# A change to a kernel

A Trainium2 kernel in raw Bass. Each change is traced through the code before it is run; then its result is given, and at the end why.

## The inputs

From the reference program:

~~~python
D_MODEL = 1024
BATCH = 1
SEQ = 128
DEPTH = 4
DEC_BATCH = 1
DEC_SEQ = 128
PAST_LEN = 128
GRID_W = 64
MIXER_KINDS = ('attn', 'mlstm', 'gla')
N_MIXERS = 3
EPS = 1e-6
ATT_HEADS = 16
ATT_KV_HEADS = 4
ATT_GROUP = ATT_HEADS // ATT_KV_HEADS
HEAD_DIM = D_MODEL // ATT_HEADS
WINDOW = 128
Q_BLOCK = 128
ROPE_BASE = 10000.0
MLSTM_HEADS = 8
MLSTM_DK = D_MODEL // MLSTM_HEADS
MLSTM_DV = 2 * D_MODEL // MLSTM_HEADS
MLSTM_CHUNK = 64
CONV_W = 3
GLA_HEADS = 4
GLA_DK = D_MODEL // 2 // GLA_HEADS
GLA_DV = D_MODEL // GLA_HEADS
GLA_GATE_RANK = 16
GLA_TAU = 16.0
GLA_CHUNK = 16
N_EXPERTS = 16
N_GROUPS = 4
EXPERTS_PER_GROUP = N_EXPERTS // N_GROUPS
TOP_K = 2
D_EXPERT = D_MODEL // 2
kernel_name = 'hybrid_dit_attn_mlstm_gla_moe_step'
~~~

The reference program's inputs, by name, type and shape:

~~~text
x_prompt: float32 [1, 128, 1024]
x_sample: float32 [1, 128, 1024]
cache_k_0: float32 [1, 128, 4, 64]
cache_v_0: float32 [1, 128, 4, 64]
state_mlstm_C_1: float32 [1, 2, 8, 256, 128]
state_mlstm_n_1: float32 [1, 2, 8, 128]
state_mlstm_m_1: float32 [1, 2, 8]
state_gla_S_2: float32 [1, 2, 4, 128, 256]
cache_k_3: float32 [1, 128, 4, 64]
cache_v_3: float32 [1, 128, 4, 64]
c: float32 [1, 1024]
c_ctx: float32 [1024]
w_mod: float32 [4, 1024, 6144]
b_mod: float32 [4, 6144]
norm1_g: float32 [4, 1024]
norm2_g: float32 [4, 1024]
final_g: float32 [1024]
router_w: float32 [1024, 16]
router_b: float32 [16]
moe_wg: float32 [4, 16, 1024, 512]
moe_wu: float32 [4, 16, 1024, 512]
moe_wd: float32 [4, 16, 512, 1024]
attn0_w_qkv: float32 [1024, 1536]
attn0_sink: float32 [16]
attn0_w_o: float32 [1024, 1024]
mlstm1_w_in: float32 [1024, 6176]
mlstm1_b_gates: float32 [32]
mlstm1_conv: float32 [3, 2048]
mlstm1_norm_g: float32 [2048]
mlstm1_w_out: float32 [2048, 1024]
gla2_w_in: float32 [1024, 3072]
gla2_w_a1: float32 [2, 1024, 16]
gla2_w_a2: float32 [2, 16, 512]
gla2_b_a: float32 [2, 512]
gla2_norm_g: float32 [1024]
gla2_w_out: float32 [1024, 1024]
attn3_w_qkv: float32 [1024, 1536]
attn3_sink: float32 [16]
attn3_w_o: float32 [1024, 1024]
~~~

## The kernel

This version passes the check below. Parts that the changes do not touch are left out, as marked.

~~~python
from contextlib import ExitStack
import numpy as np
import concourse.bass as bass
from concourse import mybir
F32 = mybir.dt.float32
I32 = mybir.dt.int32
BF16 = mybir.dt.bfloat16
ALU = mybir.AluOpType
ACT = mybir.ActivationFunctionType
AX = mybir.AxisListType
P = 128
D = 1024
T = 128
N2 = 2 * T
KD = D // P
DEPTH = 4
EPS = 1e-6
HEADS, KV, HD = 16, 4, 64
MH, MDK, MDV = 8, 128, 256
GH, GDK, GDV = 4, 128, 256
NE, NG, EPG = 16, 4, 4
FE = 512
SLOTS = 64
NPAIR = NE // 2
RING = 6
# ... lines 26 to 29 left out
    cols, at = [], 0
# ... lines 31 to 77 left out
PR = {"n1": 0, "n2": 32, "fin": 64, "cc": 72, "cl": 80, "mg": 88, "gg": 104, "ba": 112,
# ... lines 79 to 86 stand in the diff
        cs = [c for m, c in MODS[g] if m == l]
        parts.append((l, cs[0], cs[-1] + 1, MODS[g].index((l, cs[0])), [v for v in (1, 4) if 2 * v in cs]))
    return parts
def mod_done(g):
# ... lines 91 to 112 stand in the diff
POS = {chunk: n for n, chunk in enumerate(CHUNKS)}
SPARE = 3
# ... lines 115 to 138 left out
SLOT, BEHIND, LOADS = plan_slots()
# ... lines 140 to 149 stand in the diff
    return 2 * m if m else 1
# ... lines 151 to 158 left out
STEP = {name: (sem, i + 1) for sem, names in STEPS.items() for i, name in enumerate(names)}
def program(nc, I, O):
    with ExitStack() as ctx:
        def sb(name, shape, dt=F32):
            return ctx.enter_context(nc.sbuf_tensor(name, shape, dt))
        sems = {}
        def S(name):
            name = STEP[name][0] if name in STEP else name
            if name not in sems:
                sems[name] = ctx.enter_context(nc.semaphore(name))
            return sems[name]
        PS = ctx.enter_context(nc.psum_tensor("PS", [P, 8, 512], F32))
        ring = sb("ring", [P, RING, 8, 512])
        CN = sb("consts", [P, NCONST])
        PRM = sb("prm", [P, NPR])
        X = sb("X", [P, KD, N2])
        HS = sb("HS", [P, 2, KD, N2])
        H, SQ = HS[:, 0], HS[:, 1]
        RS = sb("RS", [P, 2, N2])
        MC = sb("MC", [P, 2, 96])
        CS = sb("CS", [P, KD, 62])
        RW = sb("RW", [P, KD, NE])
        RB = sb("RB", [P, NE])
        SK = sb("SK", [P, 2, HEADS])
        WGT = sb("WGT", [P, 512])
        BGT = sb("BGT", [40, 2])
        M0 = sb("M0", [40, 2])
        EXI = sb("EXI", [1, 24], I32)
        IDX = sb("IDX", [P, NPAIR], I32)
        TID = sb("TID", [P, 2], BF16)
        HR = nc.dram_tensor("token_rows", (N2, D), F32).ap()
# ... lines 190 to 201 left out
        def ar(at, *shape):
            n = int(np.prod(shape))
            assert at + n <= ARN, (at, shape)
            return shaped(arena[:, at:at + n], shape)
        def sq(at, *shape):
            return shaped(SQ[:, :, :].rearrange("p a b -> p (a b)")[:, at:at + int(np.prod(shape))], shape)
        def sm(at, *shape):
            return shaped(small[:, at:at + int(np.prod(shape))], shape)
        def c_(name):
            a, b = CONST[name]
            return CN[:, a:b]
        def prm(name, n, off=0):
            return PRM[:, PR[name] + off:PR[name] + off + n]
        def bank(b, lo=0, hi=512):
            return PS[:, b, lo:hi]
        def mod_col(l, v, k, s):
            j = (v * 8 + k) * 2 + s
            return MC[:, l % 2, j:j + 1]
# ... lines 220 to 223 left out
        ident, ones = c_("ident"), c_("ones")
        BANKS = ((4, 5), (6, 7))
        XR = ar(0, 2, 1024)
        PT = ar(4096, 3, P)
        HT = ar(0, 2, 1024)
# ... lines 229 to 235 left out
        PB = ar(7168, 2, 2, SLOTS)
# ... lines 237 to 245 stand in the diff
        KC = ar(4096, 256)
# ... lines 247 to 298 left out
        WA1 = WGT[:, 0:512].rearrange("p (k n) -> p k n", k=KD)
# ... lines 300 to 304 left out
            def run(ins, sem):
                sem = STEP[sem][0] if sem in STEP else sem
                ins.then_inc(S(sem), 1)
                count[sem] = count.get(sem, 0) + 1
                eng.wait_ge(S(sem), count[sem])
# ... lines 310 to 313 left out
        def after(eng, name):
            eng.wait_ge(S(name), STEP[name][1])
# ... lines 316 to 373 left out
        def _(sp):
            def load(n):
                kind, l, c = CHUNKS[n]
                if kind == "mz":
                    return
                if n == 1:
                    sp.wait_ge(S("load_p"), 16 * 11)
                if BEHIND[n] is not None:
                    wait(sp, *used(BEHIND[n]))
                sp.dma_start(slot_view(kind, SLOT[n]), src_of(kind, l, c)).then_inc(S(f"landed{SLOT[n]}"), 16)
            n = 0
            for l in range(DEPTH):
# ... lines 386 to 388 left out
                def early():
                    if l == 1:
                        sp.wait_ge(S("l_hn"), 16)
                        sp.wait_ge(S("out"), 64)
                    if l == 2:
                        sp.wait_ge(S("g_zt"), 4)
# ... lines 395 to 405 stand in the diff
                sp.wait_ge(S("gather"), 2 * NPAIR * (l + 1))
                for s in range(2):
                    sp.dma_start(HT[:, s], HR[P * s:P * s + P]).then_inc(S("back"), 16)
                sp.wait_ge(S("table"), l + 1)
                nx = sp.value_load(EXI[0:1, 16:17], min_val=0, max_val=8)
                before = sp.value_load(EXI[0:1, 17:18], min_val=1, max_val=64)
                with sp.If(nx > 0):
                    for j in range(3):
                        wait(sp, *used(n - RING - SPARE + j))
                    with sp.Fori(0, nx) as i:
                        e = sp.value_load(EXI[0:1, bass.ds(i, 1)], min_val=0, max_val=NE - 1)
                        sp.wait_ge(S("x_down"), before + i)
                        for j, w in enumerate(("wg", "wu", "wd")):
                            sp.dma_start(slot_view(w, SLOT[n - RING - SPARE + j]), expert_weights(w, l, e, "(k p)" if w == "wd" else "(p k)")).then_inc(S(f"x_landed{j}"), 16)
                sp.wait_ge(S("x_down"), before + nx)
            sp.wait_ge(S("down"), 2 * NPAIR * DEPTH)
            sp.dma_start(FG, I["final_g"].partition_broadcast(P)).then_inc(S("load_b"), 16)
            for s, y in enumerate(("y_prompt", "y_sample")):
                sp.wait_ge(S("y_sb"), 2 * s + 2)
                sp.dma_start(O[y][0], XR[:, s]).then_inc(S("out"), 16)
            sp.wait_ge(S("out"), 16 * (4 + 6 + 2 + 2))
            for j in range(2):
                sp.wait_ge(S(f"out_C{j}"), 16 * MH)
        @block.gpsimd
        def _(pool):
            for t in (WGT[:], CS[:], BGT[:], M0[:]):
                pool.memset(t, 0.0).then_inc(S("pad"), 1)
            pool.wait_ge(S("pad"), 4)
            gates = I["mlstm1_w_in"].rearrange("(k p) n -> p k n", p=P)[:, :, 6144:6176]
            pool.dma_start(mWG, gates).then_inc(S("load_g"), 16)
            for d in range(2):
                for g in range(2):
                    at = 16 * d + 8 * g
                    pool.dma_start(BGT[32 * d:32 * d + 8, g:g + 1],
                                   I["mlstm1_b_gates"][at:at + 8].rearrange("(h o) -> h o", o=1)).then_inc(S("load_g"), 16)
                pool.dma_start(M0[32 * d:32 * d + 8, 1:2], I["state_mlstm_m_1"][0, d].rearrange("(h o) -> h o", o=1)).then_inc(S("load_g"), 16)
            pool.dma_start(RW[:], I["router_w"].rearrange("(k p) n -> p k n", p=P)).then_inc(S("load_g"), 16)
            def rows(l):
                pool.wait_ge(S("idx"), l + 1)
                pool.wait_ge(S("rows"), 32 * (l + 1))
                for p in range(1, NPAIR):
# ... lines 447 to 457 stand in the diff
            pool.wait_ge(S("x"), KD * 5)
# ... lines 459 to 465 stand in the diff
            run = serial(act)
            A = nc.scalar.activation
            def load(dst, src, sem):
                act.dma_start(dst, src).then_inc(S(sem), 16)
# ... lines 470 to 489 left out
            act.wait_ge(S("pad"), 4)
            run(A(CS[:, :, 30], prm("cc", 8), ACT.Silu), "scalar")
# ... lines 492 to 498 stand in the diff
                for k in range(KD):
# ... lines 500 to 510 stand in the diff
                load(CK[:, :, 0], I[f"cache_k_{l}"][0], "load_ck")
                load(CK[:, :, 1], I[f"cache_k_{l}"][0], "load_ck")
# ... lines 513 to 548 left out
                run(A(KDUP[:, :, 1], bank(2).rearrange("p (j n) -> p j n", j=4), ACT.Copy), "a_kd")
                query(1)
# ... lines 551 to 557 stand in the diff
                    if m + 2 < 8:
                        query(m + 2)
                heads_out(7)
            def mlstm():
# ... lines 562 to 604 left out
                def lead(hg):
                    act.wait_ge(S("l_r"), hg + 1)
                    for s in range(2):
                        for h in range(4 * hg, 4 * hg + 4):
                            run(A(mW[:, s, 0, h], mW[:, s, 0, h], ACT.Copy, scale=mR[:, s, h:h + 1]), "l_pf")
                for i in range(8):
# ... lines 611 to 617 stand in the diff
                            keys_turned(u)
# ... lines 619 to 647 left out
                def root(half):
# ... lines 649 to 679 left out
            def gla():
                after(act, "g_u")
                run(A(gU, PS[0:64, 4, 0:N2], ACT.Copy), "g_u_sb")
                def qk(m):
                    act.wait_ge(S("g_qk"), m + 1)
                    dst = (gQ if m < 4 else gK)[:, 2 * (m % 4):2 * (m % 4) + 2]
                    run(A(dst, bank(m % 4, 0, N2).rearrange("p (s t) -> p s t", s=2), ACT.Copy,
                          scale=GDK ** -0.5 if m < 4 else 1.0), "g_qk_sb")
# ... lines 688 to 704 left out
                for i in range(2 * NB):
                    d, blk, lo, hi = gla_block(i)
# ... lines 707 to 713 left out
                    if i == 1:
                        act.wait_ge(S("g_sd"), 2)
                        run(A(gSD, gSD, ACT.Exp, scale=1.0 / 16), "g_se")
# ... lines 717 to 723 stand in the diff
                    for s in range(2):
                        run(A(gJ, bank(h, GDV * s, GDV * s + GDV), ACT.Square, accum_out=gSS[:, s, h:h + 1]), "scalar")
                def root(half):
# ... lines 727 to 739 left out
                state(2, 0)
# ... lines 741 to 754 stand in the diff
                def wts(n, par, b):
                    act.wait_ge(S("turn_w"), n + 1)
                    evac(WTS[:, par, 0:N2], bank(b, 0, N2), ACT.Copy, "wts", n + 1)
                def pair(n, par, more=True, first=False):
# ... lines 759 to 764 left out
                        wts(n + 1, 1 - par, here[1])
# ... lines 766 to 771 stand in the diff
                pair(n0 + 1, 1)
# ... lines 773 to 786 left out
            for l in range(DEPTH):
# ... lines 788 to 790 left out
                affine(2 * l, l, 0)
                wait(act, "back", 32 * l)
# ... lines 793 to 799 stand in the diff
                act.wait_ge(S("yT"), 2 * c + s + 1)
                run(A(SQ[:, 0:2].rearrange("p a b -> p (a b)"), bank(4 + 2 * s + c), ACT.Square, accum_out=YSS[:, s, c:c + 1]), f"y_sq{j}")
# ... lines 802 to 804 left out
        def _(pe):
            mm, tp = pe.matmul, pe.transpose
            def group(out, pairs, sem=None, first=True, final=True):
# ... lines 808 to 822 left out
            ins.then_inc(S("prmT"), 1)
            pe.wait_ge(S("load_x"), 32)
            for b in range(4):
                for k in (2 * b, 2 * b + 1):
                    for s in range(2):
# ... lines 828 to 840 stand in the diff
            def mod_cols(g):
                n = 2 * len(MODS[g])
                pe.wait_ge(S("mod_sb"), g + 1)
                for j in range(4):
                    ins = mm(bank(7, n * j, n * j + n), MP[g][:, P * j:P * j + P], c_("fold")[:, 0:n], start=True, stop=True)
# ... lines 846 to 862 stand in the diff
            def attention(a, l):
                w = landed(pe, POS["qkv", l, 2])
# ... lines 865 to 882 left out
                def rotate(m):
                    pe.wait_ge(S("a_q_sb"), 8 * a + m + 1)
                    mm(bank(5 + m % 2, N2, N2 + T), c_("rot"), QT[:, m, T:N2], start=True, stop=True).then_inc(S("a_q"), 1)
# ... lines 886 to 941 left out
                for m in range(3, 8):
# ... lines 943 to 945 left out
# ... lines 946 to 967 stand in the diff
# ... lines 968 to 970 left out
            def out_proj(sem, base, n0, src, r, begun=0):
                for c in range(2):
                    w = landed(pe, n0 + c)
                    for m in range(4 * c, 4 * c + 4):
# ... lines 975 to 977 left out
                        group(bank(m % 4, 0, N2), list(zip(tile(w, m % 4), [src[:, k] for k in range(KD)]))[k0:], sem, first=(k0 == 0))
            def mlstm():
                pe.wait_ge(S("load_g"), 16 * 8)
# ... lines 981 to 984 left out
                ins.then_inc(S("l_gp"), 1)
# ... lines 986 to 990 left out
                def columns():
                    rows = [mRM[0:40, 0, 0:T], mRM[0:40, 0, T:N2], mEM[0:40, 0:T], mEM[0:40, T:N2], mSC[0:40, T:N2], mROW[0:40, 2, 0:T]]
# ... lines 993 to 1000 left out
                def scores(hg):
                    pe.wait_ge(S("l_qk_sb"), 16)
                    pe.wait_ge(S("l_c0"), MH)
# ... lines 1004 to 1016 left out
                for c in range(4):
                    w = landed(pe, POS["min", 1, c])
                    for m in range(4 * c, 4 * c + 4):
                        wait(pe, "l_raw", m - 3)
                        group(bank(m % 4, 0, N2), zip(tile(w, m % 4), [H[:, k] for k in range(KD)]), "l_qk")
                        if m == 0:
# ... lines 1023 to 1029 stand in the diff
                    w = landed(pe, POS["min", 1, 4 + c])
                    for s in range(2):
                        i = 2 * c + s
                        wait(pe, "l_v_sb", i - 1)
# ... lines 1034 to 1044 stand in the diff
                    for j in range(4):
# ... lines 1046 to 1052 stand in the diff
                    ins.then_inc(S("l_kt"), 1)
# ... lines 1054 to 1063 left out
                def state(h):
                    if h < 2:
                        pe.wait_ge(S("l_o_sb"), 16)
                    wait(pe, "l_c_sb", h - 3)
# ... lines 1068 to 1101 left out
                for c in range(2):
                    for r in range(2):
                        w = landed(pe, POS["mout", 1, (c, r)])
                        for m in range(4):
# ... lines 1106 to 1121 left out
                            if c == 1 and r == 1 and m == 0:
                                pe.wait_ge(S("l_c_sb"), 5)
                                for h in range(MH):
                                    ins = mm(PS[32 * (h % 4):32 * (h % 4) + 32, 4, 0:N2], c_("win")[:, 40 - h // 4:72 - h // 4], mKW[:, h].rearrange("p a b -> p (a b)"), start=(h < 4), stop=(h >= 4))
                                ins.then_inc(S("l_n"), 1)
            def gla():
# ... lines 1128 to 1131 left out
                ins.then_inc(S("g_u"), 1)
                def qk(c):
                    w = landed(pe, POS["gin", 2, c])
# ... lines 1135 to 1141 stand in the diff
                        ins = mm(bank(4 + n // 2 % 3, N2 * (n % 2), N2 * (n % 2) + N2), WA2[32 * d:32 * d + 16, P * h:P * h + P], gU[32 * d:32 * d + 16], start=True, stop=True)
# ... lines 1143 to 1151 left out
                for i in range(4):
                    if i % 2 == 0:
                        w = landed(pe, POS["gin", 2, 2 + i // 2])
                    pe.wait_ge(S("g_qk_sb"), 5 + i)
# ... lines 1156 to 1162 stand in the diff
                    wait(pe, "g_kt_sb", u)
# ... lines 1164 to 1172 left out
                for i in range(2 * NB):
                    if i % 4 == 0:
                        w = landed(pe, POS["gin", 2, 4 + i // 4])
# ... lines 1176 to 1182 stand in the diff
                        pe.wait_ge(S("g_ki"), i + 1)
# ... lines 1184 to 1193 left out
                    if i == 5:
                        turn_keys(1)
                        after(pe, "g_am0")
# ... lines 1197 to 1203 stand in the diff
                    for j in range(4):
# ... lines 1205 to 1225 left out
                pe.wait_ge(S("g_qxm"), 2)
# ... lines 1227 to 1239 stand in the diff
                    pe.wait_ge(S("g_on"), 4 * r + 4)
# ... lines 1241 to 1247 left out
                for m in range(4):
                    pe.wait_ge(S("x"), KD * 5 + m + 1)
                    group(bank(m, 0, N2), zip(tile(w, m), [gOG[:, k] for k in range(KD)]), "g_y")
# ... lines 1251 to 1269 stand in the diff
                mm(bank(5, NE, 2 * NE), c_("lt"), M[:, 1], start=True, stop=False)
                mm(bank(5, NE, 2 * NE), ones, M[:, 0], start=False, stop=True)
                mm(PS[0:1, 5, 32:48], ones[:, 0:1], M[:, 0], start=True, stop=False)
                mm(PS[0:1, 5, 32:48], ones[:, 0:1], M[:, 1], start=False, stop=True).then_inc(S("rank"), 1)
                pe.wait_ge(S("ht_sb"), 4 * (l + 1))
                def pick(out, rows, onehot, first, final):
                    return mm(out, rows, onehot, start=first, stop=final, skip_group_check=True)
                def gather(banks, sem):
                    for k in range(KD):
                        for s in range(2):
                            ins = pick(bank(banks[k // 4], P * (k % 4), P * (k % 4) + P), HT[:, s, P * k:P * k + P],
                                       PB[:, s].rearrange("p e t -> p (e t)"), s == 0, s == 1)
                        if k in (3, 7):
                            ins.then_inc(S(sem), 1)
# ... lines 1284 to 1320 left out
                def pair(n, par, i, first=False, more=True):
                    here, there = BANKS[par], BANKS[1 - par]
                    pe.wait_ge(S("xg"), 2 * n + 1)
# ... lines 1324 to 1326 left out
                    for g in range(2):
                        ws = [landed(pe, n0 + 6 * i + 2 * g + e) for e in range(2)]
# ... lines 1329 to 1334 stand in the diff
                            pe.wait_ge(S("ys"), 2 * n)
# ... lines 1336 to 1348 left out
                    if more:
# ... lines 1350 to 1361 stand in the diff
                for i in range(1, NPAIR):
# ... lines 1363 to 1407 left out
            mod_cols(0)
# ... lines 1409 to 1418 stand in the diff
                pe.wait_ge(S("x"), KD * 2 * DEPTH + k + 1)
# ... lines 1420 to 1424 left out
        def _(v):
# ... lines 1426 to 1430 left out
            run(v.tensor_copy(PRM[:, :], bank(4, 0, NPR)), "prm")
# ... lines 1432 to 1437 left out
            def mods(g):
                v.wait_ge(S("mod_cols"), g + 1)
                n = len(MODS[g])
                rows = bank(7, 0, 8 * n).rearrange("p (j c s) -> p c j s", j=4, s=2)
                for l, lo, hi, at, scales in mod_parts(g):
                    m = MC[:, l % 2].rearrange("p (c j s) -> p c j s", j=4, s=2)[:, lo:hi]
                    bias = prm("bm", 4 * (hi - lo), 48 * l + 4 * lo).rearrange("p (c j) -> p c j", j=4)
                    run(tt(m, rows[:, at:at + hi - lo], last(bias, 2), ALU.add), "mod")
                    for vec in scales:
                        mv = MC[:, l % 2, 16 * vec:16 * vec + 16].rearrange("p (k s) -> p k s", s=2)
                        run(stt(mv, mv, 1.0, last(prm({1: "n1", 4: "n2"}[vec], 8, 8 * l), 2), ALU.add, ALU.mult), "mod")
# ... lines 1449 to 1454 stand in the diff
                if n == 0:
# ... lines 1456 to 1458 left out
                for k in range(KD):
                    if n and k + 1 < KD:
                        xn(k + 1)
# ... lines 1462 to 1468 stand in the diff
                        v.wait_ge(S("sq"), KD * n + m - 1)
                        run(tt(SQ[:, 0], SQ[:, 0], SQ[:, m - 2], ALU.add), "dve")
                    v.wait_ge(S(sem), base + m // each + 1)
                    y = src(m)
                    stt(X[:, m, 0:T], y[:, 0:T], mod_col(l, vec, m, 0), X[:, m, 0:T], ALU.mult, ALU.add)
                    stt(X[:, m, T:N2], y[:, T:N2], mod_col(l, vec, m, 1), X[:, m, T:N2], ALU.mult, ALU.add).then_inc(S("x"), 1)
            def attention(a, l):
# ... lines 1476 to 1520 left out
                turned_probs(6)
# ... lines 1522 to 1528 stand in the diff
                R = [mROW[0:40, j] for j in range(4)]
                gi, gf, e, b = R
                after(v, "l_g")
                v.wait_ge(S("load_g"), 16 * 8)
# ... lines 1533 to 1539 left out
                def both(dst, src, init, op1, ones_=ones):
                    for d in range(2):
                        for s in range(2):
                            rows = slice(32 * d, 32 * d + 8)
# ... lines 1544 to 1613 left out
                def scale(half):
# ... lines 1615 to 1627 left out
                masks(3)
# ... lines 1629 to 1635 stand in the diff
                for h in range(5, MH):
# ... lines 1637 to 1641 left out
            def gla():
# ... lines 1643 to 1660 left out
                def diff(i):
                    d, blk, lo, hi = gla_block(i)
# ... lines 1663 to 1670 left out
                for i in range(2 * NB):
                    if i + 1 < 2 * NB:
                        diff(i + 1)
                    d, blk, lo, hi = gla_block(i)
# ... lines 1675 to 1703 left out
                    run(tt(g, g, gAM[:, 4 * c:4 * c + 4], ALU.add), f"g_am{c + 1}")
# ... lines 1705 to 1711 stand in the diff
                    run(v.reciprocal(gRN[:, :, 2 * half:2 * half + 2], gRT[:, :, 2 * half:2 * half + 2]), f"g_rn{half}")
# ... lines 1713 to 1724 left out
            def moe(l):
# ... lines 1726 to 1734 left out
                def beaten(at, src):
                    c = RT[:, at:at + 32 * src.shape[1]].rearrange("p (g i j) -> p g i j", g=src.shape[1], i=4)
                    rows, other = last(src, 4), src.unsqueeze(2).broadcast_to([P, src.shape[1], 4, 4])
# ... lines 1738 to 1782 left out
                def xg(n, banks):
                    for j in range(2):
                        v.wait_ge(S("gather"), 2 * n + j + 1)
                        copy(XG[:, 4 * j:4 * j + 4], bank(banks[j]).rearrange("p (k t) -> p k t", k=4), "xg", 2 * n + j + 1)
# ... lines 1787 to 1796 left out
                n0 = NPAIR * l
                for j in range(4):
# ... lines 1799 to 1805 stand in the diff
                fl, cu = RT[0:1, 832:880], RT[0:1, 880:928]
# ... lines 1807 to 1825 left out
# ... lines 1826 to 1831 stand in the diff
                weights(3, n0 + 3)
# ... lines 1833 to 1841 left out
                with v.If(nx > 0):
                    with v.Fori(0, nx) as i:
                        e = v.value_load(EXI[0:1, bass.ds(i, 1)], min_val=0, max_val=NE - 1)
                        lo = v.value_load(EXI[0:1, bass.ds(i + 8, 1)], min_val=64, max_val=192)
# ... lines 1846 to 1897 left out
    I = {k[3:]: nc.dram_tensor(k, a.shape, F32, kind="ExternalInput").ap() for k, a in arrays.items()}
# ... lines 1899 to 1902 left out
~~~

## The check

Each version is built for the chip and then run in the instruction-level simulator with its race detector on. The run must end, and the outputs must be finite and agree with the reference within bounds. A version can fail by a data race, a semaphore race, a deadlock, NaN or inf, wrong values, a read of memory that it has not written, or a refusal by the build. The simulator fills memory that was never written with NaN and refuses most reads of bytes that still belong to an earlier tile.

## Change 1, to the kernel above

~~~diff
--- before.py
+++ after.py
@@ -79,8 +79,15 @@
       "bm": 128, "conv": 320, "n0": 368}
 NPR = 384
 ORDER = [(l, c) for l in range(DEPTH) for c in range(12)]
-MODS = [ORDER[a:b] for a, b in ((0, 4), (4, 16), (16, 32), (32, 44), (44, 48))]
-GMODS = (0, 2, 4, 6, 8, 10, 12)
+MODS = [ORDER[a:b] for a, b in ((0, 4), (4, 13), (13, 16), (16, 28), (28, 31), (31, 40), (40, 43), (43, 47), (47, 48))]
+def in_mixer(l):
+    return 2 * l + 1
+def behind_mixer(l):
+    return 2 * l + 2
+def mod_group(l, c):
+    return next(g for g, group in enumerate(MODS) if (l, c) in group)
+GMODS = (1, 2, 4, 5, 6, 8, 9)
+MMODS = (1, 2, 4, 6, 8, 9, 10, 11, 12, 12, 12, 12, 12)
 def mod_parts(g):
     parts = []
     for l in sorted({l for l, c in MODS[g]}):
@@ -91,22 +98,25 @@
     return sum(1 + len(part[4]) for h in range(g + 1) for part in mod_parts(h))
 def plan_chunks():
     chunks = []
-    mod = lambda l, lo, hi: [("mod", l, c) for c in range(lo, hi)]
-    chunks += mod(0, 0, 4)
-    chunks += [("qkv", 0, 2)] + mod(0, 4, 8) + [("qkv", 0, 0)] + mod(0, 8, 12) + [("qkv", 0, 1)] + mod(1, 0, 4)
+    mod = lambda g, lo=0, hi=12: [("mod", *u) for u in MODS[g][lo:hi]]
+    chunks += mod(0)
+    chunks += [("qkv", 0, 2)] + mod(1, 0, 4) + [("qkv", 0, 0)] + mod(1, 4, 5) + [("qkv", 0, 1)] + mod(1, 5, 9)
     chunks += [("wo", 0, 0), ("wo", 0, 1)]
     for l in range(DEPTH):
         if l == 1:
             for c in range(12):
                 chunks += {4: [("c0", 1, 0)], 8: [("mz", 1, 0)]}.get(c, [])
-                chunks += [("min", 1, c)] + ([("mod", *u) for u in MODS[2][2 * c:2 * c + 2]] if c < 8 else [])
+                chunks += mod(3, 0, 1) if c == 0 else []
+                chunks += [("min", 1, c)] + mod(3, MMODS[c], MMODS[c + 1])
             chunks += [("mout", 1, (c, r)) for c in range(2) for r in range(2)]
         if l == 2:
             for c in range(6):
-                chunks += [("gin", 2, c)] + [("mod", *u) for u in MODS[3][GMODS[c]:GMODS[c + 1]]]
+                chunks += mod(5, 0, 1) if c == 0 else []
+                chunks += [("gin", 2, c)] + mod(5, GMODS[c], GMODS[c + 1])
             chunks += [("s0", 2, 0)] + [("gout", 2, c) for c in range(2)]
         if l == 3:
-            chunks += [("qkv", 3, c) for c in (2, 0, 1)] + mod(3, 8, 12) + [("wo", 3, c) for c in range(2)]
+            chunks += mod(7, 0, 1) + [("qkv", 3, c) for c in (2, 0, 1)] + mod(7, 1) + [("wo", 3, c) for c in range(2)]
+        chunks += mod(behind_mixer(l))
         chunks += [(w, l, p + NPAIR * e) for p in range(NPAIR) for w in ("wg", "wu", "wd") for e in range(2)]
     return chunks
 CHUNKS = plan_chunks()
@@ -140,10 +150,11 @@
 WARM = (4, 4, 3, 1)
 PRESUM = (1, 5, 7)
 STEPS = {
-    "tensor_step": ["prmT", "a_rotk0", "a_dup0", "l_gp", "l_g", "l_at", "l_kt", "l_n",
-                    "g_u", "g_at0", "g_at1", "a_rotk3", "a_dup3"],
-    "vector_step": ["zero_rows", "prm", "a_ropek0", "l_abs", "l_rows", "l_ac", "g_sm", "g_am0", "g_am1", "g_am2", "g_at_sb0", "g_at_sb1", "g_rn0", "g_rn1",
-                    "a_ropek3", "y_sum"],
+    "tensor_step": ["prmT", "a_rotk0", "a_dup0", "r_x0", "l_gp", "l_g", "l_at", "l_kt", "l_n", "r_x1",
+                    "g_u", "g_at0", "g_at1", "r_x2", "a_rotk3", "a_dup3", "r_x3"],
+    "vector_step": ["zero_rows", "prm", "a_ropek0", "r_w0", "r_p0", "l_abs", "l_rows", "l_ac", "r_w1", "r_p1",
+                    "g_sm", "g_am0", "g_am1", "g_am2", "g_at_sb0", "g_at_sb1", "g_rn0", "g_rn1", "r_w2", "r_p2",
+                    "a_ropek3", "r_w3", "r_p3", "y_sum"],
     "scalar_step": ["cs", "l_gp_sb", "l_rowexp", "l_n_sb", "g_u_sb", "g_se", "g_gate", "g_root0", "g_root1", "y_sq0", "y_sq1", "y_sq2", "y_sq3", "y_root"],
 }
 def turned(m):
@@ -237,9 +248,15 @@
         WB = ar(7424, 2, 2, SLOTS)
         RT = ar(7680, 1920)
         ROOM = [ring[:, r].rearrange("p a b -> p (a b)") for r in range(RING)] + [arena[:, 9608 + 4096 * e:13704 + 4096 * e] for e in range(2)] + [HS[:, :].rearrange("p a b c -> p (a b c)")]
+        RWS = [ar(2560 if l % 3 == 0 else 0, KD, 2 * NE) for l in range(DEPTH)]
+        RPT = ar(3072, N2)
+        RSH = [ar(3328 if l % 3 == 0 else 256, KD, NE) for l in range(DEPTH)]
+        RBS = sm(512, 2, NE)
         FG = ROOM[0][:, 0:D]
         YSS, YR = sm(0, 2, 2), sm(8, 2)
-        MP = [ar(8000, 512), ar(8000, 512), ar(8192, 512), sq(1536, 512), ar(8000, 512)]
+        RSF = RS[:, :, :].rearrange("p a b -> p (a b)")
+        MP = [ar(8000, 512), ar(8000, 512), RSF, ar(8192, 512), RSF, sq(1536, 512), RSF, ar(8000, 512), RSF]
+        MB = [7 if g % 2 or g == 0 else 6 for g in range(len(MODS))]
         QT = ar(0, 8, N2)
         KR = ar(2048, 2, N2)
         KDUP = ar(2560, KV, 3, T)
@@ -395,11 +412,12 @@
                     load(n)
                     load(n + 1)
                 for q in range(SPARE, SPARE + RING):
-                    if q == (7, 5, 7, 3)[l]:
+                    if q == (6, 5, 6, 3)[l]:
                         early()
+                    if q == SPARE + RING - 1:
+                        sp.wait_ge(S("ht"), 4 * (l + 1))
+                        load(n + SPARE - 1)
                     load(n + q)
-                sp.wait_ge(S("ht"), 4 * (l + 1))
-                load(n + SPARE - 1)
                 for q in range(SPARE + RING, 3 * NE):
                     load(n + q)
                 n += 3 * NE
@@ -447,11 +465,30 @@
                     pool.wait_ge(S("gather"), 2 * NPAIR * l + 2 * max(p - 1, 1))
                     pool.indirect_dma_start(HT[:, p % 2], None, HR, bass.IndirectOffsetOnAxis(IDX[:, p:p + 1], 0),
                                             bounds_check=N2 - 1, oob_is_err=False).then_inc(S(f"slot_rows{p % 2}"), 16)
+            done = [4]
+            def own(ins):
+                ins.then_inc(S("pad"), 1)
+                done[0] += 1
+                return done[0]
+            def sample_half(l):
+                n = 2 * l + 1
+                pool.wait_ge(S("root"), n + 1)
+                pool.wait_ge(S("mod"), mod_done(mod_group(l, 9)))
+                at = {}
+                def xn(k):
+                    at[k] = own(pool.tensor_tensor(H[:, k, T:N2], X[:, k, T:N2], RS[:, 1, T:N2], ALU.mult))
+                xn(0)
+                for k in range(KD):
+                    if k + 1 < KD:
+                        xn(k + 1)
+                    pool.wait_ge(S("pad"), at[k])
+                    pool.tensor_scalar(H[:, k, T:N2], H[:, k, T:N2], mod_col(l, 4, k, 1), mod_col(l, 3, k, 1), ALU.mult, ALU.add).then_inc(S("h1"), 1)
+            sample_half(0)
             rows(0)
             pool.wait_ge(S("x"), KD * 4)
+            sample_half(1)
             pool.wait_ge(S("out"), 128)
-            pool.memset(WA1, 0.0).then_inc(S("pad"), 1)
-            pool.wait_ge(S("pad"), 5)
+            pool.wait_ge(S("pad"), own(pool.memset(WA1, 0.0)))
             for d in range(2):
                 pool.dma_start(WA1[:, :, 32 * d:32 * d + 16], I["gla2_w_a1"][d].rearrange("(k p) n -> p k n", p=P)).then_inc(S("load_a"), 16)
             rows(1)
@@ -459,7 +496,9 @@
             pool.wait_ge(S("out"), 128)
             for d in range(2):
                 pool.dma_start(WA2[32 * d:32 * d + 16, :], I["gla2_w_a2"][d]).then_inc(S("load_a2"), 16)
+            sample_half(2)
             rows(2)
+            sample_half(3)
             rows(3)
         @block.scalar
         def _(act):
@@ -492,7 +531,7 @@
             run(A(CS[:, :, 31], prm("cl", 8), ACT.Silu), "cs")
             def mods(g):
                 act.wait_ge(S("mod_rows"), ORDER.index(MODS[g][-1]) + 1)
-                run(A(MP[g], bank(7), ACT.Copy), "mod_sb")
+                run(A(MP[g], bank(MB[g]), ACT.Copy), "mod_sb")
             eps1 = c_("eps")[0:1]
             def norm(n):
                 act.preload_act_table_set("natural_log_exp_and_others")
@@ -500,11 +539,11 @@
                     act.wait_ge(S("x"), KD * (n + 1) - KD + k + 1)
                     run(A(SQ[:, k], X[:, k], ACT.Square), "sq")
                 act.wait_ge(S("sumsq"), n + 1)
-                run(A(RS[:, 0], bank(7 if n else 5, 0, N2), ACT.Ln, bias=c_("eps"), scale=1.0 / D), "scalar")
+                run(A(RS[:, 0], bank(7 if n % 2 else 5, 0, N2), ACT.Ln, bias=c_("eps"), scale=1.0 / D), "scalar")
                 run(A(RS[:, 1], RS[:, 0], ACT.Exp, scale=-0.5), "root")
-            def affine(n, l, v):
-                act.wait_ge(S("mod"), mod_done(l if v == 0 else l + 1))
-                for k in range(KD):
+            def affine(n, l, v, ks=range(KD)):
+                act.wait_ge(S("mod"), mod_done(mod_group(l, 2 * v + 3)))
+                for k in ks:
                     act.wait_ge(S("xn"), KD * n + k + 1)
                     run(A(H[:, k, 0:T], H[:, k, 0:T], ACT.Identity, bias=mod_col(l, v, k, 0), scale=mod_col(l, v + 1, k, 0)), "h0")
             def attention(a, l):
@@ -551,7 +590,7 @@
                 for m in range(8):
                     probs(m)
                     if m == 7:
-                        mods(l + 1)
+                        mods(in_mixer(l))
                     turned_probs(m)
                     if m:
                         heads_out(m - 1)
@@ -611,7 +650,7 @@
                     act.wait_ge(S("l_v"), i + 1)
                     run(A(mV[:, i % 2, 512 * (i // 2):512 * (i // 2) + 512], bank(4 + i % 2), ACT.Copy), "l_v_sb")
                     if i == 7:
-                        mods(2)
+                        mods(in_mixer(1))
                     if i < 2:
                         silu(14 + i)
                         for u in range(4 * i, 4 * i + 4):
@@ -717,7 +756,7 @@
                     if i >= 6:
                         state(i - 6, i - 6)
                 run(A(gR, gR, ACT.Silu), "g_gate")
-                mods(3)
+                mods(in_mixer(2))
                 run(A(sm(636, 1)[0:1], eps1, ACT.Sqrt), "scalar")
                 def squares(h):
                     act.wait_ge(S("g_o"), h + 1)
@@ -741,14 +780,17 @@
                 state(3, 1)
             def moe(l):
                 run(A(RT[0:1, 480:481], eps1, ACT.Sigmoid), "scalar")
+                affine(2 * l + 1, l, 3, range(2))
                 act.wait_ge(S("logit"), l + 1)
                 run(A(RT[:, 256:288].rearrange("p (s e) -> p s e", s=2), PS[:, 4:6, 0:NE], ACT.Sigmoid), "score")
+                affine(2 * l + 1, l, 3, range(2, KD))
                 for b in range(4):
+                    c, s = b // 2, b % 2
                     act.wait_ge(S("ht"), 4 * l + b + 1)
-                    rows = HT[:, b // 2].rearrange("t (k p) -> t p k", k=KD)[:, 64 * (b % 2):64 * (b % 2) + 64]
-                    run(A(rows, bank(b).rearrange("t (p k) -> t p k", k=KD), ACT.Copy), "ht_sb")
-                    if b % 2:
-                        load(HR[P * (b // 2):P * (b // 2) + P], HT[:, b // 2], "rows")
+                    rows = HT[:, s].rearrange("t (k p) -> t p k", k=KD)[:, 64 * c:64 * c + 64]
+                    run(A(rows, bank(2 * s + c).rearrange("t (p k) -> t p k", k=KD), ACT.Copy), "ht_sb")
+                    if c:
+                        load(HR[P * s:P * s + P], HT[:, s], "rows")
                 def evac(dst, src, func, sem, value):
                     A(dst, src, func).then_inc(S(sem), 1)
                     act.wait_ge(S(sem), value)
@@ -766,6 +808,7 @@
                     for j in range(2):
                         act.wait_ge(S("down"), 2 * n + j + 1)
                         evac(YS[:, 512 * j:512 * j + 512], bank(here[j]), ACT.Copy, "ys", 2 * n + j + 1)
+                mods(behind_mixer(l))
                 n0 = NPAIR * l
                 wts(n0, 0, 2)
                 pair(n0, 0, first=True)
@@ -793,7 +836,6 @@
                 (lambda: attention(l // 3, l), mlstm, gla)[l % 3]()
                 act.wait_ge(S("out"), (32, 128, 160, 192)[l])
                 norm(2 * l + 1)
-                affine(2 * l + 1, l, 3)
                 moe(l)
             run(A(sm(636, 1)[0:1], eps1, ACT.Sqrt), "scalar")
             for j, (s, c) in enumerate(((0, 0), (1, 0), (0, 1), (1, 1))):
@@ -828,13 +870,16 @@
                         ins = tp(bank(b, N2 * (k % 2) + T * s, N2 * (k % 2) + T * s + T), XR[:, s, P * k:P * k + P], ident)
                 ins.then_inc(S("xT"), 1)
             after(pe, "cs")
-            def mod_rows(g, i):
+            def mod_rows(g, i, ks=range(KD)):
+                if i >= len(MODS[g]):
+                    return
                 l, c = MODS[g][i]
                 w = landed(pe, POS["mod", l, c])
-                for k in range(KD):
+                for k in ks:
                     r = 32 * (k % 4)
-                    ins = mm(PS[r:r + 32, 7, :], CS[:, k, 30 - 2 * i:62 - 2 * i], w[:, k], start=(i == 0 and k < 4), stop=(i == len(MODS[g]) - 1 and k >= 4))
-                ins.then_inc(S("mod_rows"), 1)
+                    ins = mm(PS[r:r + 32, MB[g], :], CS[:, k, 30 - 2 * i:62 - 2 * i], w[:, k], start=(i == 0 and k < 4), stop=(i == len(MODS[g]) - 1 and k >= 4))
+                if k == KD - 1:
+                    ins.then_inc(S("mod_rows"), 1)
             def mod_run(g, lo, hi):
                 for i in range(lo, hi):
                     mod_rows(g, i)
@@ -846,17 +891,17 @@
                 ins.then_inc(S("mod_cols"), 1)
             def sumsq(n):
                 if n:
-                    pe.wait_ge(S("mod"), mod_done((n + 1) // 2))
+                    pe.wait_ge(S("mod"), mod_done(n))
                 parts = (0, 6, 7) if n in PRESUM else range(KD)
                 for k in parts:
                     pe.wait_ge(S("sq"), KD * n + k + 1)
                     if n in PRESUM and k == 0:
                         pe.wait_ge(S("x"), KD * (n + 1))
-                    ins = mm(bank(7 if n else 5, 0, N2), ones, SQ[:, k], start=(k == 0), stop=(k == KD - 1))
+                    ins = mm(bank(7 if n % 2 else 5, 0, N2), ones, SQ[:, k], start=(k == 0), stop=(k == KD - 1))
                 ins.then_inc(S("sumsq"), 1)
-            def warm(n):
+            def warm(n, b=6):
                 for _ in range(n):
-                    mm(bank(6, 0, N2), ident, c_("slot1"), start=True, stop=True)
+                    mm(bank(b, 0, N2), ident, c_("slot1"), start=True, stop=True)
             def h_ready(n, k=KD - 1):
                 pe.wait_ge(S("h0"), KD * n + k + 1)
                 pe.wait_ge(S("h1"), KD * n + k + 1)
@@ -946,22 +991,24 @@
                     scores(m - 1)
                     query(m, 1)
                     if l == 0 and m == 3:
-                        mod_run(1, 4, 8)
+                        mod_run(1, 4, 5)
                     values(m - 2)
                     rotate(m)
-                n = len(MODS[l + 1])
-                mod_run(l + 1, n - 4, n - 3)
+                g = in_mixer(l)
+                n = len(MODS[g])
+                if l == 0:
+                    mod_run(g, n - 4, n - 3)
                 turn_probs(6)
                 turn_out(5)
                 scores(7)
-                mod_run(l + 1, n - 3, n - 2)
+                mod_run(g, n - 3, n - 2)
                 values(6)
-                mod_run(l + 1, n - 2, n)
+                mod_run(g, n - 2, n)
                 turn_probs(7)
                 turn_out(6)
-                mod_cols(l + 1)
+                mod_cols(g)
                 values(7)
-                pe.wait_ge(S("mod"), mod_done(l + 1))
+                pe.wait_ge(S("mod"), mod_done(g))
                 pe.wait_ge(S("a_o"), 8 * a + 7)
                 w = landed(pe, POS["wo", l, 0])
                 group(bank(0, 0, N2), [(w[:, k, 0:P], OT[:, k]) for k in range(KD - 1)], None, final=False)
@@ -1023,7 +1070,7 @@
                             gates()
                         if m == 11:
                             columns()
-                    mod_run(2, 2 * c, 2 * c + 2)
+                    mod_run(3, MMODS[c], MMODS[c + 1])
                 after(pe, "l_abs")
                 pe.wait_ge(S("l_raw"), 16)
                 for c in range(4):
@@ -1034,11 +1081,11 @@
                         group(bank(4 + i % 2), [(H[:, k, T * s:T * s + T], w[:, k]) for k in range(KD)], "l_v")
                         if c == 0:
                             turn_c0(4 * s, 4 * s + 4)
-                    mod_run(2, 8 + 2 * c, 10 + 2 * c)
+                    mod_run(3, MMODS[4 + c], MMODS[5 + c])
                     if c == 1:
                         scores(0)
                         scores(1)
-                mod_cols(2)
+                mod_cols(in_mixer(1))
                 def turn(u):
                     hg, s = u // 2, u % 2
                     pe.wait_ge(S("l_pc"), 4 * u + 4)
@@ -1046,7 +1093,7 @@
                         ins = tp(bank(u, T * j, T * j + T), mW[:, s, 0, 4 * hg + j], ident)
                     ins.then_inc(S("l_pt"), 1)
                 def turn_k():
-                    pe.wait_ge(S("mod"), mod_done(2))
+                    pe.wait_ge(S("mod"), mod_done(in_mixer(1)))
                     after(pe, "l_ac")
                     for h in range(MH):
                         ins = tp(bank(6 + h // 4, T * (h % 4), T * (h % 4) + T), mQK[:, 8 + h, 0:T], ident)
@@ -1135,7 +1182,7 @@
                     for m in range(4):
                         wait(pe, "g_qk_sb", 4 * c + m - 3)
                         group(bank(m, 0, N2), zip(tile(w, m), [H[:, k] for k in range(KD)]), "g_qk")
-                    mod_run(3, GMODS[c], GMODS[c + 1])
+                    mod_run(5, GMODS[c], GMODS[c + 1])
                 def gates(lo, hi):
                     for n in range(lo, hi):
                         d, h = n // 4, n % 4
@@ -1156,7 +1203,7 @@
                     s = i % 2
                     group(bank(i), [(H[:, k, T * s:T * s + T], w[:, k]) for k in range(KD)], "g_v")
                     if s:
-                        mod_run(3, GMODS[2 + i // 2], GMODS[3 + i // 2])
+                        mod_run(5, GMODS[2 + i // 2], GMODS[3 + i // 2])
                 pe.wait_ge(S("g_abs"), 2)
                 def turn_keys(u):
                     after(pe, "g_sm")
@@ -1176,7 +1223,7 @@
                     wait(pe, "g_r_sb", i - 1)
                     group(bank(4 + i % 2, 0, N2), zip(tile(w, i % 4), [H[:, k] for k in range(KD)]), "g_r")
                     if i == 3:
-                        mod_run(3, GMODS[4], GMODS[5])
+                        mod_run(5, GMODS[4], GMODS[5])
                     if i % 2:
                         d = i // NB
                         pe.wait_ge(S("g_v_sb"), 4)
@@ -1197,7 +1244,7 @@
                         state(0, 0)
                     if i == 6:
                         state(1, 1)
-                mod_run(3, GMODS[5], GMODS[6])
+                mod_run(5, GMODS[5], GMODS[6])
                 pe.wait_ge(S("g_r_sb"), 8)
                 def turn_scores(c):
                     after(pe, f"g_am{c + 1}")
@@ -1227,13 +1274,13 @@
                 pe.wait_ge(S("g_s_sb"), 2)
                 output(0)
                 output(1)
-                mod_cols(3)
+                mod_cols(in_mixer(2))
                 output(2)
                 output(3)
                 turn_back(0)
                 state(2, 0)
                 state(3, 1)
-                pe.wait_ge(S("mod"), mod_done(3))
+                pe.wait_ge(S("mod"), mod_done(in_mixer(2)))
                 turn_back(1)
                 w = landed(pe, POS["gout", 2, 0])
                 for r in range(2):
@@ -1251,19 +1298,19 @@
             def moe(l):
                 n0 = POS["wg", l, 0]
                 n = 2 * l + 1
-                if l == 0:
-                    pe.wait_ge(S("load_g"), 16 * 8)
+                gb = behind_mixer(l)
+                after(pe, f"r_p{l}")
+                for s in range(2):
+                    mm(bank(4 + s, 0, NE), ones, RBS[:, s], start=True, stop=False)
+                    ins = mm(bank(4 + s, 0, NE), RPT[:, T * s:T * s + T], c_("fold")[:, NE * s:NE * s + NE], start=False, stop=True)
+                ins.then_inc(S("logit"), 1)
+                mod_rows(gb, 1)
                 for k in range(KD):
                     h_ready(n, k)
                     for s in range(2):
-                        ins = mm(bank(4 + s, 0, NE), H[:, k, T * s:T * s + T], RW[:, k], start=(k == 0), stop=(k == KD - 1))
-                ins.then_inc(S("logit"), 1)
-                for s in range(2):
-                    for c in range(2):
-                        for k in range(4 * c, 4 * c + 4):
-                            ins = tp(bank(2 * s + c, P * (k % 4), P * (k % 4) + P), H[:, k, T * s:T * s + T], ident)
-                        ins.then_inc(S("ht"), 1)
-                warm(WARM[2])
+                        ins = tp(bank(2 * s + k // 4, P * (k % 4), P * (k % 4) + P), H[:, k, T * s:T * s + T], ident)
+                        if k % 4 == 3:
+                            ins.then_inc(S("ht"), 1)
                 pe.wait_ge(S("routed"), l + 1)
                 M = RT[:, 384:416].rearrange("p (s e) -> p s e", s=2)
                 mm(bank(5, 0, NE), c_("lt"), M[:, 0], start=True, stop=True)
@@ -1329,6 +1376,7 @@
                         up(ws, here[g], "up", 2 * n + 2 if g == 0 else None)
                         if first and g == 0:
                             slot_id()
+                            mod_cols(gb)
                         if not first and g == 0:
                             if i == 1:
                                 pe.wait_ge(S("idx"), l + 1)
@@ -1350,12 +1398,13 @@
                         pe.wait_ge(S("wts"), n + 2)
                     down(ws, 1, here[1], (0, 1))
                     if first:
+                        pe.wait_ge(S("mod"), mod_done(gb))
                         turned_rows()
                     down(ws, 1, here[1], (2, 3)).then_inc(S("down"), 1)
                 q0 = NPAIR * l
-                warm(WARM[3])
+                mod_rows(gb, 2)
                 pe.wait_ge(S("pw"), 36 * l + 4)
-                gather(BANKS[1], "gather")
+                gather((0, 1), "gather")
                 pe.wait_ge(S("pw"), 36 * l + 8)
                 turn_w(2, "turn_w")
                 pair(q0, 0, 0, first=True)
@@ -1409,10 +1458,18 @@
             for l in range(DEPTH):
                 if l:
                     sumsq(2 * l)
-                    warm(WARM[0])
+                    mod_rows(in_mixer(l), 0)
                 (lambda: attention(l // 3, l), mlstm, gla)[l % 3]()
+                after(pe, f"r_w{l}")
+                if l == 1:
+                    pe.wait_ge(S("l_c_sb"), MH)
+                for k in range(KD):
+                    pe.wait_ge(S("x"), KD * (2 * l + 1) + k + 1)
+                    r = 32 * (k % 4)
+                    ins = mm(PS[r:r + 32, 5, 0:N2], RWS[l][:, k], X[:, k], start=(k < 4), stop=(k >= 4))
+                ins.then_inc(S(f"r_x{l}"), 1)
                 sumsq(2 * l + 1)
-                warm(WARM[1])
+                mod_rows(behind_mixer(l), 0)
                 pe.wait_ge(S("x"), KD * (2 * l + 2))
                 moe(l)
             for k in range(KD):
@@ -1449,6 +1506,12 @@
             def norm(n, l=None, vec=None):
                 v.wait_ge(S("x"), KD * (n + 1))
                 v.wait_ge(S("root"), n + 1)
+                if n % 2:
+                    after(v, f"r_x{l}")
+                    run(tt(RPT, bank(5, 0, N2), RS[:, 1], ALU.mult), f"r_p{l}")
+                    for k in range(KD):
+                        tt(H[:, k, 0:T], X[:, k, 0:T], RS[:, 1, 0:T], ALU.mult).then_inc(S("xn"), 1)
+                    return
                 def xn(k):
                     tt(H[:, k], X[:, k], RS[:, 1], ALU.mult).then_inc(S("xn"), 1)
                 xn(0)
@@ -1462,7 +1525,18 @@
                     if l is not None:
                         v.wait_ge(S("xn"), KD * n + k + 1)
                         ts(H[:, k, T:N2], H[:, k, T:N2], mod_col(l, vec + 1, k, 1), mod_col(l, vec, k, 1), ALU.mult, ALU.add).then_inc(S("h1"), 1)
+            def router(l):
+                if l == 0:
+                    v.wait_ge(S("load_g"), 16 * 8)
+                shift, scale = [MC[:, l % 2, 16 * vec:16 * vec + 16].rearrange("p (k s) -> p k s", s=2) for vec in (3, 4)]
+                for s in range(2):
+                    run(tt(RSH[l], RW[:, :, :], shift[:, :, s:s + 1].broadcast_to([P, KD, NE]), ALU.mult), "dve")
+                    run(v.tensor_reduce(RBS[:, s], RSH[l].rearrange("p k e -> p e k"), AX.X, ALU.add), "dve")
+                for s in range(2):
+                    run(tt(RWS[l][:, :, NE * s:NE * s + NE], RW[:, :, :], scale[:, :, s:s + 1].broadcast_to([P, KD, NE]), ALU.mult), "dve" if s == 0 else f"r_w{l}")
             def residual(sem, base, l, vec, src, each=1):
+                if each == 1:
+                    router(l)
                 n = 2 * l + 1
                 for m in range(KD):
                     if each == 1 and n in PRESUM and m >= 3:
@@ -1522,7 +1596,7 @@
                 maxima(7)
                 divide(6)
                 turned_probs(7)
-                mods(l + 1)
+                mods(in_mixer(l))
                 divide(7)
                 residual("a_y", 8 * a, l, 2, lambda m: bank(m % 4, 0, N2))
             def mlstm():
@@ -1629,7 +1703,7 @@
                 weights(1)
                 join(0)
                 join(1)
-                mods(2)
+                mods(in_mixer(1))
                 for h in range(5):
                     hidden(h)
                 scale(0)
@@ -1705,7 +1779,7 @@
                 for c in range(2):
                     after(v, f"g_at{c}")
                     run(v.tensor_copy(gAT[:, 4 * c:4 * c + 4], bank(4 + c).rearrange("p (j t) -> p j t", j=4)), f"g_at_sb{c}")
-                mods(3)
+                mods(in_mixer(2))
                 def scaled(half):
                     h = 2 * half + 1
                     after(v, f"g_root{half}")
@@ -1799,7 +1873,7 @@
                     slots(NPAIR * (j // 2), j % 2, j // 2, S1[:, 0:SLOTS], False).then_inc(S("pw"), 1)
                 v.wait_ge(S("pw"), 36 * l + 4)
                 weights(0, n0)
-                xg(n0, BANKS[1])
+                xg(n0, (0, 1))
                 weights(1, n0 + 1)
                 onehot(0)
                 onehot(1)
@@ -1826,6 +1900,7 @@
                 idf = RT[:, 480:480 + NPAIR - 1]
                 go(ts(idf, bank(3, 1, NPAIR), -1.0, 2.0 * P, ALU.mult, ALU.add))
                 go(v.tensor_copy(IDX[:, 1:NPAIR], idf), "idx")
+                mods(behind_mixer(l))
                 pair(n0, 0)
                 weights(2, n0 + 2)
                 pair(n0 + 1, 1)
~~~

### Trace

1. The diff in order.
 - `MODS` becomes nine groups, with `in_mixer`/`behind_mixer`, `GMODS` and `MMODS`; the chunk order follows.
 - `STEPS` gains `r_x`, `r_w`, `r_p`.
 - New buffers `RWS`, `RPT`, `RSH` (arena) and `RBS` (small); `MP` partly aliases `RS`; `MB` chooses PSUM bank 6 or 7.
 - sp: `early()` moves, and the `ht` wait and `load(n + SPARE - 1)` come before the last ring load.
 - pool: `sample_half`, counted on `pad`, incrementing `h1`.
 - act: `norm` bank 5/7, split `affine`, reordered `ht`, `mods(behind_mixer(l))`.
 - pe: logits from X, behind-group mod rows in bank 6, first gather in banks 0 and 1, warms dropped.
 - vector: odd `norm` shortened, `router` added, mods renamed.

2. Groups. `MODS`: g0 (0,0..3); g1 (0,4..11),(1,0); g2 (1,1..3); g3 (1,4..11),(2,0..3); g4 (2,4..6); g5 (2,7..11),(3,0..3); g6 (3,4..6); g7 (3,7..10); g8 (3,11). Does a scale vector ever split? Vector 1 needs chunks 2,3 and vector 4 needs 8,9; each pair sits in one group, so `2 * v in cs` scales complete data. Layer 3's gate chunk 11 comes from g8, done in moe before its residual. Layer 2's vector 2 (chunks 4,5) is in g4, done in moe 1. All on time.

3. Chunk order against consumption.
 - Layer 0: qkv2, g1[0:4], qkv0, g1[4], qkv1, g1[5:9]. pe runs `mod_run(1, 4, 5)`, then n=9: 5..6, 6..7, 7..9. The run of 0..4 is in left-out lines.
 - Layer 1: row 0 after `sumsq(2)`, then MMODS 1-2, 2-4, 4-6, 6-8, 8-9, 9-10, 10-11, 11-12: twelve rows.
 - Layer 2: row 0, then 1-2, 2-4, 4-5, 5-6, 6-8, 8-9: nine.
 - Layer 3: n=4: row 0, 1-2, 2-4.
 - Behind groups: rows 0, 1, 2, with `if i >= len(MODS[g]): return` for g8.
 `mod_rows` counts 4, 13, 16, 28, 31, 40, 43, 47, 48 equal the act waits `ORDER.index(MODS[g][-1]) + 1`.

4. Loader deadlock? Assuming consecutive ring reuse, `load(n+6)` would stand behind the first behind chunk in layers 0 and 2; `early()` at q=6 precedes that. The `ht` wait at q=8 needs `mod_rows(gb, 1)` and H, not chunk n+8. The last behind row is consumed before the gather without needing n+8. No cycle appears; `plan_slots` is left out.

5. Steps. pe issues a_dup0, r_x0, l_gp…l_n, r_x1, g_at1, r_x2, a_dup3, r_x3, as the list. Vector: `r_w{l}` at the head of the mixer residual, `r_p{l}` in the odd norm, after g_rn1 in layer 2. Values match program order.

6. Router arithmetic. `RWS` is [128,8,32]; for each k a [32,256] product goes to quadrant k%4 of bank 5, `start=(k < 4)`, so each quadrant is cleared once, by its own first matmul. The Trainium skill's PSUM page says the clear covers only written quadrants of the bank, so the four do not erase each other. `RPT` multiplies by the reciprocal root. `fold` sums rows 16s+e over quadrants, consistent with its use in `mod_cols`. `RBS` sums RW·shift over k and `ones` sums partitions. The logits equal H·RW.

7. Who writes the inputs first? `router` needs MC vectors 3 and 4: the vector queue ran `mods(in_mixer(l))` with waits beforehand, and chunk 6 came with the preceding behind group. RW: `v.wait_ge(S("load_g"), 16 * 8)`, and eight DMAs are counted (1+4+2+1). The removed pe wait is replaced. `after(pe, r_w)` covers RWS and RBS; `after(pe, r_p)` covers RPT.

8. Pool half. Does `h1` from two engines race? Pool's odd round waits `root` n+1, which follows x and hence vector's even h1 increments. The next even round follows pe's `h_ready` for all k. Rounds are ordered. In place: `xn(k+1)` is issued, then `wait_ge(S("pad"), at[k])`; pool is FIFO, so that count means xn(k) finished. `pad` starts at 4, and the WA1 memset uses the same counter. Operands are SBUF fp32 only, legal for this engine. The act half: `xn` counts 8 per norm, `h0` likewise.

9. RS reused as `MP`. Can act overwrite RS while pool or vector reads it? `mods(behind_mixer(l))` comes after four `ht` waits; the last `ht` needs `h_ready(n, 7)`, so every h0 and h1 is done, and with them all reads of `RS[:, 1]`. The next norm writes RS only after x of the moe residual, which follows vector's `mods`, hence pe's read in `mod_cols`. Ordered.

10. Bank 6. Rows for gb begin after `sumsq(2l+1)`, when all act squares, and so act's mixer copies, are past. The printed warms that wrote bank 6 in this span are gone, and the first gather uses banks 0 and 1 after `ht_sb` reaches 4(l+1). Act copies bank 6 before `mod_cols` writes bank 7. Bank 7 is next in `BANKS[1]`; `pe.wait_ge(S("mod"), mod_done(gb))` stands before `turned_rows()`. No deadlock: act's `mods` needs only rows issued before the gather, and vector's follows idx, fed by `slot_id()` issued before `mod_cols(gb)`.

11. Bank 5. Even `sumsq` uses it once moe's x has started, after vector's earlier moe reads in its queue; act's serial squares follow its own reads. Row 0 of the next mixer group in bank 7 comes after all x. The X matmul in bank 5: attention's y needs every head, closing head readers; mlstm has `pe.wait_ge(S("l_c_sb"), MH)`; in gla the state bank is in left-out lines, though g_r occupies 4 and 5 while states 0 and 1 run.

12. `ht` order: pe increments (k=3: s0,s1; k=7: s0,s1); act takes c=b//2, s=b%2 and bank 2s+c. These match. HS receives chunk n+2 only after `ht`; logits no longer read H.

13. Arena. In layers 0 and 3, 2560..2816, 3072..3328 and 3328..3456 lie in `KDUP` (2560..4096), whose score readers finish before the residual. In mlstm and gla the owners of 0..384 and 3072..3328 are left out. HT at 0..2048 is written after `r_x`. `early()` rooms start at 9608, clear of these.

14. Weighing. No fault follows from the printed lines. The riskiest new access is the RS overlay, closed by the act wait on `ht`; then bank 7 under `mod_cols`, closed by the `mod` wait before `turned_rows()`. What remains open is unseen overlap in mlstm and gla, a data race if any. The forecast is that the version will pass.

Verdict before the run: it passes the check (chance of passing: 75 in 100).

### Result

The version passed the check. It also gave the right result on a Trainium2 chip.

## Why change 1 passed

A near version failed with a data race:

~~~text
PsumBankConflict: PSUM bank conflict (core 0): DVE READ(PS) and the earlier PE WRITE(PS) both use PSUM bank 3, partitions 0-31, and nothing orders them: the earlier instruction is PE instruction #466 and engine DVE is only synchronized with PE instructions through #465.
Prior Instruction I-4057 :  PE Matmult wait:S[x]>=9 out=[dt.float32@PS_set+1536:[[4096, 32], [1, 256]]] in=[dt.float32@X_set:[[2048, 128], [1, 256]], dt.float32@arena_set+2560:[[17800, 128], [1, 32]]] start_tensor_calc=True stop_tensor_calc=False tile_size=(128, 32) tile_position=(0, 0) 
[cut]
~~~

From that version to this one:

~~~diff
--- before.py
+++ after.py
@@ -1462,8 +1462,10 @@
                 (lambda: attention(l // 3, l), mlstm, gla)[l % 3]()
                 after(pe, f"r_w{l}")
+                if l == 1:
+                    pe.wait_ge(S("l_c_sb"), MH)
                 for k in range(KD):
                     pe.wait_ge(S("x"), KD * (2 * l + 1) + k + 1)
                     r = 32 * (k % 4)
-                    ins = mm(PS[r:r + 32, 3, 0:N2], RWS[l][:, k], X[:, k], start=(k < 4), stop=(k >= 4))
+                    ins = mm(PS[r:r + 32, 5, 0:N2], RWS[l][:, k], X[:, k], start=(k < 4), stop=(k >= 4))
                 ins.then_inc(S(f"r_x{l}"), 1)
                 sumsq(2 * l + 1)
@@ -1507,5 +1509,5 @@
                 if n % 2:
                     after(v, f"r_x{l}")
-                    run(tt(RPT, bank(3, 0, N2), RS[:, 1], ALU.mult), f"r_p{l}")
+                    run(tt(RPT, bank(5, 0, N2), RS[:, 1], ALU.mult), f"r_p{l}")
                     for k in range(KD):
                         tt(H[:, k, 0:T], X[:, k, 0:T], RS[:, 1, 0:T], ALU.mult).then_inc(S("xn"), 1)
~~~

The weakest place is the X-times-router product on PE. It starts while the vector engine is still in `residual`, because its own wait on `x` is not for all eight chunks: `KD * (2 * l + 1) + k + 1`, which is 9 for layer 0, k=0.

In layer 0 the residual reads `bank(m % 4, 0, N2)`, that is banks 0 to 3. The passing version writes the product to `PS[r:r + 32, 5, 0:N2]`, so the two engines use different banks.

The near version wrote bank 3. Its message names PS+1536 (bank 3), `S[x]>=9` and partitions 0-31, which is the k=0 matmul. The vector read is not identified; it is likely y for m=7, since 7 % 4 = 3 and vector was synchronized only through the preceding PE instruction, #465. Nothing orders that read before #466, which would also overwrite columns 0 to 255 of that quadrant.

The deciding rule comes from the message and from the Trainium skill's PSUM page: two engines must not use one bank and quadrant at once. Bank 5 also brought `pe.wait_ge(S("l_c_sb"), MH)` for layer 1, likely to let readers of mLSTM state finish; their banks are not printed, and bank 5 without that wait was not run.

The trace in hindsight. Step 11 decided it: it asked who still reads bank 5 and found the `l_c_sb` wait. It did not state the more telling fact, that the overlapping residual in layer 0 reads only banks 0 to 3, and step 14 ranked the RS overlay as the main risk instead.

One clause of step 7 is too broad: chunk 6 comes with the preceding behind group only for layers 2 and 3 (g4 and g6). For layers 0 and 1 it is in g1 and g3, which are the mixers' own groups, so the conclusion that `mods(in_mixer(l))` runs before `router` still holds. The recounted groups, row totals, load count and arena spans agree with the code.

Steps 4, 11 and 13 rested partly on left-out lines: the slot plan, the gla state bank and the arena owners in mlstm and gla. The simulator pass found no race in those places on its run, and the chip run gave the right result.

To carry over. When a PE product is started chunk by chunk behind a vector loop, list every PSUM bank that the loop's remaining trips still read. A wait for one chunk does not free a bank that a later chunk uses.
